# A change to a kernel

A Trainium2 kernel in raw Bass. Each change is traced through the code before it is run; then its result is given, and at the end why.

## The inputs

From the reference program:

~~~python
D_MODEL = 1024
BATCH = 1
SEQ = 256
DEPTH = 1
CHUNK = 64
D_RNN = 1280
H_RNN = 16
RNN_BLOCK = D_RNN // H_RNN
CONV_A = 4
LRU_C = 8.0
H_ATT = 16
HEAD_DIM = 64
D_ATT = H_ATT * HEAD_DIM
Q_BLOCK = 128
D_FF = 3 * D_MODEL
CONV_F = 3
N_BRANCH = 2
D_IN = 2 * D_RNN + 3 * D_ATT + H_ATT + N_BRANCH * D_MODEL
RMS_EPS = 1e-6
DEPTH_2 = 2
N_MIXERS = 2
N_A_LAYERS = (DEPTH_2 + 1) // 2
N_B_LAYERS = DEPTH_2 // 2
HGRN_EXPAND = 128
HGRN_HEADS = D_MODEL // HGRN_EXPAND
HGRN_FDIM = HGRN_HEADS * HGRN_EXPAND
HGRN_IDIM = D_MODEL // HGRN_HEADS
HGRN_CHUNK = 64
ATTN_HEADS = 8
ATTN_HEAD_DIM = D_MODEL // ATTN_HEADS
MOBA_BLOCK = 256
MOBA_TOPK = 3
MOBA_QCHUNK = 32
REL_BUCKETS = 32
REL_MAX_DISTANCE = 1024
D_FF_2 = -(-(8 * D_MODEL) // (3 * 256)) * 256
_drawn_inputs = setup_inputs
def setup_inputs(seed=0):
    out = dict(first_inputs(seed))
    for name, value in second_inputs(seed + 1).items():
        if name != "x":
            out[name + "_2"] = value
    return out
def setup_inputs(seed=0):
    import zlib
    import numpy as np
    out = dict(_drawn_inputs(seed))
    spreads = {}
    factors = {'b_rg_a': 8.0,
     'b_rg_x': 8.0,
     'b_merge': 8.0,
     'conv_f_b': 5.976,
     'norm_mix_2': 6.742,
     'norm_ffn_2': 4.567,
     'hgrn_lb_logits_2': 8.0,
     'hgrn_out_norm_2': 8.0,
     'final_norm_2': 2.832}
    for name, (base, spread) in spreads.items():
        noise = np.random.default_rng([zlib.crc32(name.encode()), seed]).standard_normal(out[name].shape)
        drawn = base * np.exp(spread * noise) if base else spread * noise
        out[name] = __import__('jax').numpy.asarray(drawn.astype(out[name].dtype))
    for name, factor in factors.items():
        out[name] = (out[name] * factor).astype(out[name].dtype)
    return out
~~~

## The kernel

This version passes the check below. Parts that the changes do not touch are left out, as marked.

~~~python
from contextlib import ExitStack
import concourse.bass as bass
from concourse import mybir
F32 = mybir.dt.float32
F32R = mybir.dt.float32r
I32 = mybir.dt.int32
ACT = mybir.ActivationFunctionType
ALU = mybir.AluOpType
AX = mybir.AxisListType
P = 128
S = 256
D = 1024
C = D // P
D_RNN = 1280
R = D_RNN // P
RNN_BLOCK = 80
H_FOX, DH_FOX = 16, 64
H_MOBA, DH_MOBA = 8, 128
BUCKETS = 32
F1 = 3 * D // P
# ... lines 21 to 23 left out
NEG = -1.0e30
TINY = 1.0e-18
BLK = 8
RING = 4
# ... lines 28 to 34 stand in the diff
PART, TILE = {}, {}
_p = _t = 0
for _name, _parts, _tiles in PHASES:
    PART[_name], TILE[_name] = _p, _t
# ... lines 39 to 43 left out
for _name, _n in [("mix_pre", C), ("mix_post", C), ("conv_w", 4 * R), ("conv_b", R), ("b_a", R), ("b_x", R),
                  ("lam", R), ("b_merge", 2 * C), ("ffn_pre", C), ("ffn_post", C), ("fconv_w", 3 * 2 * F1),
                  ("fconv_b", 2 * F1), ("norm_mix", 2 * C), ("norm_ffn", 2 * C), ("lb", 2 * C), ("out_norm", C),
# ... lines 47 to 50 left out
LEVELS, TAKEN = 8, 6
UNITS = 82
def build(nc, stream, par_d, x_d, wf_d, table_d, onehot_d, ident_d, mask_d, lmask_d, out_d):
    scr = nc.dram_tensor("bias_rows", [H_MOBA, P, EXT], F32, kind="Internal")
    row = nc.dram_tensor("bias_row", [H_MOBA, EXT], F32, kind="Internal")
    with ExitStack() as ctx:
# ... lines 57 to 60 left out
        raw = sb("raw", [P, RING, BLK * P])
        w_hi = sb("w_hi", [P, RING, BLK * P], F32R)
        w_lo = sb("w_lo", [P, RING, BLK * P], F32R)
        h_two = sb("h_two", [P, C, 2, S], F32R)
        u_two = sb("u_two", [P, F1, 2, S], F32R)
        F = sb("work", [P, UNITS, S])
# ... lines 67 to 77 left out
        bank = [ctx.enter_context(nc.psum_tensor(f"bank{i}", [P, 512], F32)) for i in range(8)]
# ... lines 79 to 81 left out
        u_hi, u_lo = u_two[:, :, 0, :], u_two[:, :, 1, :]
        X = F[:, 52:60, :]
        RSTD = F[:, 81, :]
        SQT, ACC, SQL = F[:, 24, :], F[:, 25, :], F[:, 26, :]
        M = F[:, 12:20, :]
        SQ, HT = F[:, 60:68, :], F[:, 32:40, :]
        ext = flat(F[0:H_MOBA, 60:62, :])[:, 0:EXT]
        onehot = flat(F[0:BUCKETS, 44:46, :])[:, 0:EXT]
        table = F[0:BUCKETS, 46, 0:H_MOBA]
        XA, GA, XC = F[:, 0:10, :], F[:, 0:10, :], F[:, 10:20, :]
        QZ = [F[:, 20:28, :], F[:, 52:60, :]]
        KZ, V = [F[:, 28:36, :], F[:, 44:52, :]], F[:, 36:44, :]
        WF_TWO = u_two[:, 2 * R + 2, :, :].rearrange("p z t -> p (z t)")[:, 0:3 * C * H_FOX].rearrange(
            "p (c z f) -> p c z f", c=C, z=3)
# ... lines 96 to 102 stand in the diff
        INP, OG = F[:, 32:40, :], F[:, 40:48, :]
        LM = flat(F[:, 48:51, :]).bitcast(I32).rearrange("p (l z j) -> p l z j", l=TAKEN, z=2)
        EB = [F[:, 0:8, :], F[:, 60:68, :]]
        PD = F[:, 68:76, :]
        PX = F[:, 76:80, :].rearrange("p u (z t) -> p (u z) t", z=2)
        ONES_ROW = F[:, 80, :]
        OH = F[:, 16:24, :]
        CK, LK = KK, OG
# ... lines 111 to 113 left out
        def units(u, start, dims):
            return bass.AP(tensor=F, offset=u * S + start, ap=[[UNITS * S, P]] + dims)
# ... lines 116 to 130 left out
        H_REV, RSTD_REV = u_two[:, 2 * C:3 * C, :, 0:P], F[:, 51, 0:P]
        h_turned, rstd_turned = sem("h_turned"), sem("rstd_turned")
        FG_T, CUM_T, KK_T, CK_T, QS_T, PD_T = (toks(x) for x in (FG, CUM, KK, CK, QS, PD))
        EB_T = [toks(x) for x in EB]
        MQ, MK, MV = F[:, 0:8, :], F[:, 8:16, :], F[:, 32:40, :]
        BIAS = flat(F[:, 68:80, :]).rearrange("p (h e) -> p h e", h=H_MOBA)
        def col(name, c=0):
            return par[:, COLS[name] + c:COLS[name] + c + 1]
        def dcol(name, e):
            return par[:, bass.ds(e + COLS[name], 1)]
# ... lines 141 to 146 left out
        part_done, evacuated = sem("part_done"), sem("evacuated")
# ... lines 148 to 162 left out
        tap_done, taps_done, xch_ready, xcl_ready = (
            sem(n) for n in ("tap_done", "taps_done", "xc_hi_ready", "xc_lo_ready"))
# ... lines 165 to 167 left out
        s_mm, s_evac, mx_done, negmax, exp_done, rsum_done, p_ready, pt_mm, pt_copied, pv_mm, y_hi, y_lo = (
# ... lines 169 to 171 left out
        pair_free, gate_ready, uh_ready, ul_ready = (
            sem(n) for n in ("pair_free", "gate_ready", "u_hi_ready", "u_lo_ready"))
# ... lines 174 to 181 left out
        u_conv, f_raw, q_ready, og_ready = sem("conv_tap_ready"), sem("forget_sigmoid"), sem("q_ready"), sem("og_ready")
# ... lines 183 to 191 left out
        def lin(i, m, c):
            return c if isinstance(i, int) else i * m + c
# ... lines 194 to 201 left out
        X_SRC = {"ffn": (x_ready, 0), "n0": (x_ready, C), "f0": (x_ready, 2 * C), "n1": (evacuated, TILE["down1"]),
                 "f1": (evacuated, TILE["mo"]), "final": (evacuated, TILE["down2"])}
        PAIR_SUMS = ["mix", "ffn", "n0"]
        POOL_SUMS = ["post", "post2", "o", "f0", "n1", "f1", "final"]
        LAST_BY_ACT = ["post", "post2", "final"]
# ... lines 207 to 215 stand in the diff
            _n += n_tiles
        HALVES = {"up1": 0, "up2": 2 * F2}
        H_COUNT = {n: 8 * i for i, n in enumerate(["mix", "ffn", "n0", "f0", "n1", "f1"])}
        @block.sync
        def _(sp):
            sp.dma_start(par[:, 0:C], par_d[:, 0:C]).then_inc(gain_in, 16)
            for n in range(RING):
                if n < 2:
                    half = slice(n * C // 2, (n + 1) * C // 2)
# ... lines 225 to 229 left out
            def load(i, c):
                sp.wait_ge(lo_ready, lin(i, RING, c) - RING + 1)
                src = (stream[bass.ds(lin(i, RING, c), 1), :, :].rearrange("o p f -> p (o f)")
                       if not isinstance(i, int) else stream[c])
                sp.dma_start(raw[:, c % RING, :], src).then_inc(landed[c % RING], 16)
            with sp.Fori(1, 1 + loops) as i:
# ... lines 236 to 240 left out
        def _(act):
            A = nc.scalar.activation
            def hi(i, m, c):
                if isinstance(i, int) and c >= PARTS:
                    return
                slot = c % RING
                act.wait_ge(landed[slot], lin(i, 16 * m // RING, 16 * (c // RING + 1)))
                A(w_hi[:, slot, :], raw[:, slot, :], ACT.Copy).then_inc(hi_ready, 1)
            def multiplied(c, i=0, m=0):
                act.wait_ge(part_done, lin(i, m, c + 1))
            def out_of(t):
                return bank[t % BANKS][:, 0:S]
            def low_half(t):
                A(LOW[:, t % BANKS, :], bank[t % BANKS][:, S:2 * S], ACT.Copy).then_inc(low_out, 1)
# ... lines 255 to 266 left out
            def split(norm, c):
# ... lines 268 to 271 left out
                A(h_hi[:, c, :], X[:, c, :], ACT.Copy, scale=col(NEXT[norm], GAIN0[norm] + c)).then_inc(hh_ready, 1)
# ... lines 273 to 277 left out
            for c in range(C):
                split("mix", c)
                if c % 4 == 3:
                    hi(0, 0, c // 4)
            for c in range(C):
# ... lines 283 to 288 stand in the diff
                for t in (2 * p, 2 * p + 1):
                    act.wait_ge(taps_done, t + 1)
# ... lines 291 to 304 stand in the diff
                if p >= 2:
                    conv_high(p - 2)
            def exponentials():
# ... lines 308 to 325 left out
            def token_pair(name, n, dst, scale):
                multiplied(PART[name] + n + 1)
                for tok in range(2):
                    src = out_of(TILE[name] + n + tok)
                    A(dst[:, 4 * tok + n // 2, :], src, ACT.Copy, scale=scale[:, tok:tok + 1]).then_inc(evacuated, 1)
                for j in range(2):
                    hi(0, 0, PART[name] + n + j + HI_AHEAD)
            act.wait_ge(col_ready, 1)
            for n in range(0, C, 2):
# ... lines 335 to 339 left out
                if n == 4:
                    logarithms()
                    A(touch, touch, ACT.Sigmoid)
            act.wait_ge(row_out, 16)
            for n in range(8):
                multiplied(PART["gates"] + n)
                m, g = n // 4, n // 2 % 2
                for j, o in enumerate(GATE_PARTS[n % 2]):
                    src = bank[4 + 2 * (n % 2) + j // 2][:, j % 2 * S:j % 2 * S + S]
                    dst, b = (IG, "b_x") if m == 0 else (RG, "b_a")
                    A(dst[:, 5 * g + o, :], src, ACT.Sigmoid, bias=col(b, 5 * g + o)).then_inc(gates_evac, 1)
# ... lines 351 to 358 left out
            for t in range(R):
                lru_decay(t)
                multiplied(PART["ga"] + t)
                A(GA[:, t, :], out_of(TILE["ga"] + t), ACT.Copy).then_inc(evacuated, 1)
# ... lines 363 to 369 left out
            def lru_out(t):
                act.wait_ge(ya_done, t + 1)
                A(u_hi[:, R + t, :], GA[:, t, :], ACT.Copy).then_inc(yah, 1)
# ... lines 373 to 378 left out
            def copy_pt(n):
# ... lines 380 to 382 left out
                A(att_pt[:, n % 2, :], bank[6][:, 0:EXT], ACT.Copy).then_inc(pt_copied, 1)
            def head_out(n, t):
                act.wait_ge(pv_mm, n + 1)
                A(u_hi[:, t, :], bank[7][:, 0:S], ACT.Copy).then_inc(y_hi, 1)
            def merge_gate(n):
                act.wait_ge(evacuated, TILE["sa"] + n + 1)
                dst = (SGA if n < C else SGB)[:, n % C, :]
                A(dst, dst, ACT.Sigmoid, bias=col("b_merge", n)).then_inc(sg_ready, 1)
            act.wait_ge(der_ready, 5)
            gates_done = 0
            for s in range(4 * C):
# ... lines 394 to 398 left out
                multiplied(PART["qk"] + s)
                hi(0, 0, PART["qk"] + s + HI_AHEAD)
# ... lines 401 to 405 left out
                if s == 1:
                    lru_gelu()
                if s == H_FOX + 3:
# ... lines 409 to 420 stand in the diff
                multiplied(PART["wo"] + t)
                if t == 0:
                    norm_tables()
                if t == C - 1:
                    A(SQL, out_of(TILE["wo"] + t), ACT.Square).then_inc(last_sq, 1)
                A(M[:, t, :], out_of(TILE["wo"] + t), ACT.Copy).then_inc(evacuated, 1)
                if t == C - 1:
                    rms("post")
                hi(0, 0, PART["wo"] + t + HI_AHEAD)
            for c in range(C):
                split("ffn", c)
# ... lines 432 to 443 stand in the diff
                    act.wait_ge(pair_free, lin(i, 2, p + 1))
# ... lines 445 to 451 stand in the diff
                    A(GB[:, p, :], YB[:, 2 * p, :], ACT.Gelu_apprx_tanh).then_inc(gate_ready, 1)
            up_tiles(0, first=True)
            with act.Fori(1, 2 * F1 // 4) as i:
                up_tiles(i)
            for j in range(F1):
                multiplied(PART["down"] + j)
                if j == F1 - 1:
                    A(SQL, out_of(TILE["down"] + j // 3), ACT.Square).then_inc(last_sq, 1)
                    act.wait_ge(evacuated, TILE["down"] + j // 3)
                    A(M[:, j // 3, :], out_of(TILE["down"] + j // 3), ACT.Copy).then_inc(evacuated, 1)
                elif j % 3 == 2:
                    low_half(TILE["down"] + j // 3)
                if j == 0:
                    norm_tables()
# ... lines 466 to 471 stand in the diff
            hi(0, 0, PART["hf"] + HI_AHEAD)
            rms("n0")
# ... lines 474 to 484 stand in the diff
                    A(CUM, FG, ACT.Ln).then_inc(logf_ready, 1)
                    A(LK, KK, ACT.Ln, bias=der[:, D_TINY:D_TINY + 1]).then_inc(logk_ready, 1)
                if t == 5:
                    A(later(U_EB[1], 1), later(U_KK, 1), ACT.Copy).then_inc(pair_keys, 1)
                act.wait_ge(evacuated, TILE["hq"] + t + 1)
                A(QS_T[:, :, t, :], QS_T[:, :, t, :], ACT.Silu).then_inc(q_ready, 1)
                multiplied(PART["hq"] + t)
                hi(0, 0, PART["hq"] + t + HI_AHEAD)
# ... lines 493 to 501 left out
            def take_wide(l):
                b = 2 ** l
                h = b // 2
                for g in range(2):
# ... lines 506 to 508 left out
                    for z in range(2):
                        for n in range(P // b):
                            rows = slice(n * b + z * h, n * b + z * h + h)
                            cols = slice(n * b + (1 - z) * h, n * b + (1 - z) * h + h)
                            last = A(PD_T[rows, z, 4 * g:4 * g + 4, cols], src[rows, z, :, n * h:(n + 1) * h], ACT.Copy)
                    last.then_inc(lev_sel, 1)
            def gate_tile(t):
                multiplied(PART["hg"] + t)
                hi(0, 0, PART["hg"] + t + HI_AHEAD)
            act.wait_ge(col_ready, 2)
            level_decay(2)
            for n in range(0, C, 2):
                token_pair("hi", n, INP, RCOL)
# ... lines 522 to 530 left out
            act.wait_ge(evacuated, TILE["hg"] + C - 2)
            A(OG[:, 0:C - 2, :], OG[:, 0:C - 2, :], ACT.Sigmoid).then_inc(og_ready, 1)
            gate_tile(6)
            for g in range(2):
                act.wait_ge(lev_mm, 2 * LEVELS + g + 1)
                A(PX[:, 4 * g:4 * g + 4, :], bank[4 + g][:, :].rearrange("p (h t) -> p h t", h=4),
                  ACT.Copy).then_inc(px_copied, 1)
            multiplied(PART["hg"] + 7)
            def head_out_hi(c):
                act.wait_ge(o_gated, c + 1)
                A(u_hi[:, c, :], OH[:, c, :], ACT.Copy).then_inc(oh_hi, 1)
# ... lines 542 to 545 left out
            act.wait_ge(evacuated, TILE["hg"] + C)
            A(OG[:, C - 2:C, :], OG[:, C - 2:C, :], ACT.Sigmoid).then_inc(og_ready, 1)
# ... lines 548 to 563 left out
            def swiglu(name):
                with act.Fori(0, 2 * F2 // 4) as i:
                    A(touch, touch, ACT.Silu)
                    for j in range(4):
                        multiplied(PART[name] + j, i, 4)
                        low_half(TILE[name] + j)
                        if j % 2:
                            act.wait_ge(evacuated, lin(i, 4, TILE[name] + j))
                            A(GB[:, j // 2, :], GR[:, j // 2, :], ACT.Silu).then_inc(gate_ready, 1)
# ... lines 573 to 610 left out
            for j in range(3 * C):
# ... lines 612 to 617 left out
                if j % 3 == 2:
                    c = j // 3
                    act.wait_ge(evacuated, TILE["down2"] + c + 1)
                    if c == C - 1:
                        A(SQL, X[:, c, :], ACT.Square).then_inc(last_sq, 1)
                    A(HT[:, c, :], X[:, c, :], ACT.Copy, scale=col("final", c)).then_inc(fin_scaled, 1)
# ... lines 624 to 631 left out
        def _(dve):
            v = nc.vector
            chain = Chain(dve, dve_step)
            def lo(i, m, c):
                if isinstance(i, int) and c >= PARTS:
                    return
                slot = c % RING
                dve.wait_ge(hi_ready, lin(i, m, c + 1))
                v.tensor_tensor(w_lo[:, slot, :], raw[:, slot, :], w_hi[:, slot, :].bitcast(F32),
                                ALU.subtract).then_inc(lo_ready, 1)
            def multiplied(c, i=0, m=0):
                dve.wait_ge(part_done, lin(i, m, c + 1))
            def out_of(t):
                return bank[t % BANKS][:, 0:S]
            def step(name, j):
                lo(0, 0, PART[name] + j + LO_AHEAD)
# ... lines 648 to 652 left out
            def h_low(norm, c):
                dve.wait_ge(hh_ready, H_COUNT[norm] + c + 1)
                v.scalar_tensor_tensor(out=h_lo[:, c, :], in0=X[:, c, :], scalar=col(NEXT[norm], GAIN0[norm] + c),
                                       in1=h_hi[:, c, :].bitcast(F32), op0=ALU.mult,
                                       op1=ALU.subtract).then_inc(hl_ready, 1)
            def normed(dst, t):
                v.tensor_tensor(dst, out_of(t), RSTD, ALU.mult).then_inc(evacuated, 1)
            def add_normed(norm, gain, n0, after):
                rstd(norm)
                def scaled(c, n):
                    dve.wait_ge(evacuated, TILE["wo" if norm == "post" else "down"] + c + n)
# ... lines 664 to 685 left out
            for c in range(C):
                h_low("mix", c)
                if c % 4 == 3:
                    lo(0, 0, c // 4)
# ... lines 690 to 695 stand in the diff
                l0, l1 = (par[:, COLS["lb"] + C * r:COLS["lb"] + C * r + C] for r in range(2))
                chain.wait(v.tensor_tensor(der[:, D_LB:D_LB + C], l0, l1, ALU.max))
                for r, l in enumerate((l0, l1)):
                    v.tensor_tensor(der[:, D_E + C * r:D_E + C * r + C], l, der[:, D_LB:D_LB + C],
                                    ALU.subtract).then_inc(der_ready, 1)
            def forget_weights():
# ... lines 702 to 705 left out
                v.tensor_tensor(WF_TWO[:, :, 2:3, :], w, WF_TWO[:, :, 0:1, :].bitcast(F32),
                                ALU.subtract).then_inc(wf_split, 1)
            def taps(p):
                pair = (2 * p, 2 * p + 1)
                for j in (1, 2, 3):
                    for t in pair:
                        if j == 1:
                            dve.wait_ge(xc_tap, t + 1)
                        else:
                            dve.wait_ge(tap_step, 4 * p + 2 * (j - 2) + t % 2 + 1)
                        ins = v.scalar_tensor_tensor(out=XC[:, t, j:S], in0=XA[:, t, 0:S - j],
                                                     scalar=col("conv_w", (3 - j) * R + t), in1=XC[:, t, j:S],
                                                     op0=ALU.mult, op1=ALU.add)
                        ins.then_inc(taps_done if j == 3 else tap_step, 1)
            for p in range(R // 2):
                for t in (2 * p, 2 * p + 1):
# ... lines 722 to 728 stand in the diff
                    columns(1)
# ... lines 730 to 736 stand in the diff
                chain.wait(v.tensor_scalar(der[:, D_NSP:D_NSP + R], lam, -1.0, 0.0, ALU.mult, ALU.max))
                chain.wait(v.tensor_tensor(der[:, D_SP:D_SP + R], der[:, D_SP:D_SP + R], der[:, D_NSP:D_NSP + R],
                                           ALU.add))
# ... lines 740 to 749 left out
            def forget_sums():
                dve.wait_ge(f_ln, 1)
                z, az = att_s[0:H_FOX, 0, 0:S], att_s[0:H_FOX, 1, 0:S]
                chain.wait(v.tensor_scalar(z, z, 0.0, None, ALU.min))
                chain.wait(v.tensor_tensor(az, az, z, ALU.subtract))
# ... lines 755 to 771 stand in the diff
                if n == 0:
                    forget_sums()
                if n == 4:
# ... lines 775 to 779 left out
            def lru_scan(t):
                dve.wait_ge(b_done, t + 1)
                v.tensor_tensor_scan(XC[:, t, :], RG[:, t, :], IG[:, t, :], 0.0, ALU.mult,
                                     ALU.add).then_inc(scan_done, 1)
            def lru_lo(t):
                dve.wait_ge(yah, t + 1)
                v.tensor_tensor(u_lo[:, R + t, :], GA[:, t, :], u_hi[:, R + t, :].bitcast(F32),
                                ALU.subtract).then_inc(yal, 1)
# ... lines 788 to 802 left out
            def head_low(t, count):
                dve.wait_ge(y_hi, count)
                v.tensor_tensor(u_lo[:, t, :], bank[7][:, 0:S], u_hi[:, t, :].bitcast(F32),
                                ALU.subtract).then_inc(y_lo, 1)
# ... lines 807 to 815 left out
            for t in range(R):
                step("ga", t)
# ... lines 818 to 824 left out
            dve.wait_ge(evacuated, TILE["qk"])
            dve.wait_ge(k_zero, 2)
            dve.wait_ge(qz_one, 2)
            for s in range(4 * C):
                if 0 <= s - 6 < H_FOX and s % 2:
                    head_low((s - 6) // 2, (s - 6) // 2 + 1)
                step("qk", s)
                if 0 <= s - 3 < H_FOX:
                    probabilities(s - 3)
                for t in SCANS.get(s, []):
                    lru_scan(t)
                for t in SCANS.get(s - 3, []):
                    lru_lo(t)
                multiplied(PART["qk"] + s)
                t = s // 2 % C
                if s >= 2 * C:
                    normed((SGA if s < 3 * C else SGB)[:, s % C, :], TILE["qk"] + s)
                elif s % 2:
                    for o in (0, DH_FOX):
                        rows = slice(o, o + DH_FOX)
                        ins = v.tensor_tensor(KZ[o // DH_FOX][rows, t, :], out_of(TILE["qk"] + s)[rows, :], RSTD[rows, :],
                                              ALU.mult)
                    ins.then_inc(evacuated, 1)
                else:
                    for o in (0, DH_FOX):
                        rows = slice(o, o + DH_FOX)
                        ins = v.scalar_tensor_tensor(out=QZ[o // DH_FOX][rows, t, :], in0=out_of(TILE["qk"] + s)[rows, :],
                                                     scalar=DH_FOX ** -0.5, in1=RSTD[rows, :], op0=ALU.mult,
                                                     op1=ALU.mult)
                    ins.then_inc(evacuated, 1)
                if s == 0:
                    lru_gain(R - 1)
                if 0 <= s - 2 < H_FOX:
                    fox_shift(s - 2)
# ... lines 859 to 879 stand in the diff
                step("wo", t)
            dve.wait_ge(x_back, 16)
            add_normed("post", "mix_post", 0, "ffn")
            def up_pair(i, p, first=False, second=False):
                pair = (2 * p, 2 * p + 1)
                for j in pair:
                    multiplied(PART["up"] + j, i, 4)
                    normed(UB[:, j, :], TILE["up"] + j)
                if not second:
                    lo(i, 4, PART["up"] + (2 if first else pair[0]) + LO_AHEAD)
                for j in pair:
                    dve.wait_ge(u_conv, lin(i, 4, j + 1))
                    v.scalar_tensor_tensor(out=YB[:, j, 1:S], in0=UB[:, j, 0:S - 1],
                                           scalar=dcol("fconv_w", lin(i, 4, 2 * F1 + j)), in1=YB[:, j, 1:S],
                                           op0=ALU.mult, op1=ALU.add).then_inc(tap_done, 1)
                for j in pair:
                    dve.wait_ge(tap_done, lin(i, 4, j + 1))
                    v.scalar_tensor_tensor(out=YB[:, j, 2:S], in0=UB[:, j, 0:S - 2],
                                           scalar=dcol("fconv_w", lin(i, 4, j)), in1=YB[:, j, 2:S],
                                           op0=ALU.mult, op1=ALU.add).then_inc(taps_done, 1)
                if not second:
                    lo(i, 4, PART["up"] + (3 if first else pair[1]) + LO_AHEAD)
            step("up", 0)
            step("up", 1)
            rstd("ffn")
            up_pair(0, 0, first=True)
            up_pair(0, 1, second=True)
# ... lines 907 to 914 stand in the diff
                    v.tensor_tensor(M[:, t, :], out_of(TILE["down"] + t), LOW[:, (TILE["down"] + t) % BANKS, :],
                                    ALU.add).then_inc(evacuated, 1)
            add_normed("post2", "ffn_post", C, "n0")
            def gate_key(t):
                dve.wait_ge(f_raw, t + 1)
                f = FG_T[:, :, t, :]
# ... lines 921 to 924 left out
            def normed_halves(dst, c, t):
                v.tensor_tensor(dst[:, 0, c, :], out_of(t)[:, 0:P], RSTD[:, 0:P], ALU.mult)
                v.tensor_tensor(dst[:, 1, c, ::-1], out_of(t)[:, P:S], RSTD[:, P:S], ALU.mult).then_inc(evacuated, 1)
            step("hf", 0)
            step("hf", 1)
            rstd("n0")
            for t in range(C):
# ... lines 932 to 939 stand in the diff
                normed_halves(QS_T, t, TILE["hq"] + t)
                step("hq", t)
                if t == 0:
# ... lines 943 to 950 left out
                for c in {2: [0, 1], 3: [2], 4: [3], 5: [4, 5], 6: [6], 7: [7]}.get(t, []):
# ... lines 952 to 954 left out
            def args_later(l):
                v.tensor_tensor(packed_queries(U_EB[l % 2], l), later(U_CUM, l), middle(U_CUM, l),
                                ALU.subtract).then_inc(arg_ready, 1)
            def args_earlier(l):
                v.tensor_tensor(packed_keys(U_EB[l % 2], l), middle(U_CUM, l), early(U_CK, l),
                                ALU.subtract).then_inc(arg_ready, 1)
            def level_args(l):
                dve.wait_ge(lev_mm, 2 * (l - 1))
                if l == LEVELS:
                    v.tensor_tensor(EB_T[0][:, 0, :, :], CUM_T[:, 0, :, P - 1:P].to_broadcast([P, C, P]),
                                    CK_T[:, 0, :, :], ALU.subtract).then_inc(arg_ready, 1)
# ... lines 966 to 968 left out
            def level_queries(l):
                dve.wait_ge(dec_ready, l - 1)
                up, q = ((EB_T[0][:, 1, :, :], QS_T[:, 1, :, :]) if l == LEVELS else
                         (packed_queries(U_EB[l % 2], l), later(U_QS, l)))
                v.tensor_tensor(up, up, q, ALU.mult).then_inc(x_up, 1)
# ... lines 974 to 998 left out
            v.tensor_tensor(CK, CUM, LK, ALU.subtract).then_inc(ck_ready, 1)
# ... lines 1000 to 1003 left out
            for l in range(3, LEVELS + 1):
# ... lines 1005 to 1010 left out
                if l >= 7:
                    dve.wait_ge(evacuated, TILE["hg"])
# ... lines 1013 to 1026 left out
            def head_lo(c):
                dve.wait_ge(oh_hi, c + 1)
                v.tensor_tensor(u_lo[:, c, :], OH[:, c, :], u_hi[:, c, :].bitcast(F32),
                                ALU.subtract).then_inc(oh_lo, 1)
# ... lines 1031 to 1037 left out
            for t in range(C):
# ... lines 1039 to 1048 left out
                dve.wait_ge(evacuated, TILE["ho"] + t + 1)
# ... lines 1050 to 1053 left out
            def add_branch(name, per, norm):
                for j in range(per * C):
# ... lines 1056 to 1059 left out
                    if j % per == per - 1:
# ... lines 1061 to 1066 left out
                        v.tensor_tensor(X[:, t, :], X[:, t, :], out_of(TILE[name] + t), ALU.add).then_inc(evacuated, 1)
                if norm != "final":
                    h_low(norm, C - 1)
            def swiglu(name, norm, pairs0):
                step(name, 0)
                rstd(norm)
                def pair_tile(i, j, first=False):
                    if j % 2 == 0:
                        dve.wait_ge(pair_free, lin(i, 2, pairs0 + j // 2 + 1))
# ... lines 1076 to 1082 left out
                    v.tensor_tensor(dst, dst, RSTD, ALU.mult).then_inc(evacuated, 1)
# ... lines 1084 to 1105 left out
            dve.wait_ge(evacuated, TILE["mqk"])
# ... lines 1107 to 1133 left out
        def _(pool):
# ... lines 1135 to 1151 left out
            for t in range(R):
                pool.wait_ge(xch_ready, t + 1)
                g.tensor_tensor(u_lo[:, t, :], XC[:, t, :], u_hi[:, t, :].bitcast(F32),
                                ALU.subtract).then_inc(xcl_ready, 1)
            pool.wait_ge(ext_ready, 1)
            pool.dma_start(bass.AP(tensor=row, offset=0, ap=[[EXT, H_MOBA], [1, EXT]]), ext).then_inc(row_out, 16)
# ... lines 1158 to 1171 left out
            for t in range(R):
# ... lines 1173 to 1176 left out
                pool.wait_ge(evacuated, TILE["ga"] + t + 1)
# ... lines 1178 to 1187 left out
            pool.dma_start(bass.AP(tensor=scr, offset=0, ap=[[P * EXT, H_MOBA], [EXT, P], [1, EXT]]),
                           bass.AP(tensor=row, offset=0, ap=[[EXT, H_MOBA], [0, P], [1, EXT]])).then_inc(ext_out, 16)
# ... lines 1190 to 1194 left out
            for pair in range(2):
                g.memset(PB[:, pair, 0:1], 0.0).then_inc(pair_free, 1)
# ... lines 1197 to 1208 left out
                            ins.then_inc(acc_ready, 1)
            def products(i, pair, pairs0, tiles_ready, t0):
                pool.wait_ge(gate_ready, lin(i, 2, pairs0 + pair + 1))
# ... lines 1212 to 1218 stand in the diff
            def swiglu(name, pairs0):
                with pool.Fori(0, F2 // 2) as i:
# ... lines 1221 to 1229 stand in the diff
                g.tensor_copy(H_REV[:, c, :, :], h_two[:, c, :, P:S][:, :, ::-1]).then_inc(h_turned, 1)
            pool.wait_ge(rstd_ready, NORMS["n0"] + 1)
            g.tensor_copy(RSTD_REV, RSTD[:, P:S][:, ::-1]).then_inc(rstd_turned, 1)
# ... lines 1233 to 1244 left out
            swiglu("up1", F1)
            pool.wait_ge(ext_out, 16)
            for j, (a, e) in enumerate([(0, P), (P, EXT)]):
                pool.dma_start(BIAS[:, :, a:e], bass.AP(tensor=scr, offset=255 - P * j,
# ... lines 1249 to 1251 left out
            swiglu("up2", F1 + F2)
# ... lines 1253 to 1258 left out
        def _(pe):
            mm = nc.tensor.matmul
            def three(t, slot, b, r_two, start, stop, wide=False):
                s = slice(b * P, (b + 1) * P)
                if wide:
                    pair, own = bank[t % BANKS][:, :], bank[t % BANKS][:, 0:S]
                    both = r_two.rearrange("p z t -> p (z t)")
                    if not stop:
                        mm(pair, w_hi[:, slot, s], both, start=start, stop=False)
                    last = mm(own, w_lo[:, slot, s], r_two[:, 0, :], start=False, stop=False)
                    if stop:
                        last = mm(pair, w_hi[:, slot, s], both, start=False, stop=True)
                    return last
                out = bank[t % BANKS][:, 0:S] if isinstance(t, int) else t
# ... lines 1273 to 1275 left out
            def free_bank(i, m, t):
                if t >= BANKS or not isinstance(i, int):
                    pe.wait_ge(evacuated, lin(i, m, t - BANKS + 1))
# ... lines 1279 to 1288 left out
            def tiles(c, t, n, x_two=h_two, wide=False):
                with pe.Fori(0, n // 4) as i:
                    for j in range(4):
                        tile(i, c + j, t + j, x_two, wide=wide)
# ... lines 1293 to 1376 left out
            def down(name, KT, n0):
                for j in range(24):
# ... lines 1379 to 1382 left out
                    for b in range(min(BLK, KT - BLK * (j % 3))):
                        k = BLK * (j % 3) + b
                        if j < 3:
                            pe.wait_ge(ul_ready, n0 + k + 1)
# ... lines 1387 to 1400 left out
                tile(0, PART["xa"] + t, TILE["xa"] + t)
# ... lines 1402 to 1437 left out
            def transposes(n):
# ... lines 1439 to 1442 left out
                for j in range(3):
                    ks = slice(j * P, (j + 1) * P)
                    last = nc.tensor.transpose(bank[6][:, ks], att_s[:, b, ks], ident[:, :])
                last.then_inc(pt_mm, 1)
            def fox_scores(h):
                t, out = h // 2, bank[4 + h % 2]
                pe.wait_ge(evacuated, TILE["qk"] + 2 * t + 2)
# ... lines 1450 to 1461 left out
            def fox_values(t):
                pe.wait_ge(pt_copied, 2 * t + 2)
                if t >= 1:
                    pe.wait_ge(y_lo, t)
# ... lines 1466 to 1480 left out
            for s in range(3 * C):
                tile(0, PART["qk"] + s, TILE["qk"] + s)
                if 0 <= s - 4 < H_FOX:
                    transposes(s - 4)
                if 0 <= s - 2 < H_FOX:
                    fox_scores(s - 2)
# ... lines 1487 to 1492 stand in the diff
                    if b == 0:
                        pe.wait_ge(lo_ready, PART["pa"] + n + 1)
                    if t == 0:
                        pe.wait_ge(yal, k + 1)
                    if k == 0:
                        free_bank(0, 0, TILE["pa"] + t)
# ... lines 1499 to 1506 stand in the diff
            stat("post")
            keep_clock(14)
            after_branch("ffn", "up", 2 * F1)
            down("down", F1, 0)
            stat("post2")
            keep_clock(14)
            after_branch("n0", "hf", 2 * C)
# ... lines 1514 to 1542 left out
            def hi_tile(n, tok):
                token_tile(PART["hi"], TILE["hi"], n, tok, rev=tok == 1)
# ... lines 1545 to 1596 left out
            def moba_scores(h):
                out = bank[4 + h % 2]
                pe.wait_ge(evacuated, TILE["mqk"] + 2 * h + 2)
# ... lines 1600 to 1602 left out
            def moba_values(h):
                pe.wait_ge(y_lo, C + h)
# ... lines 1605 to 1616 left out
            def first(t, blocks):
# ... lines 1618 to 1642 left out
def kernel(**inputs):
# ... lines 1644 to 1647 left out
    def parts_of(w):
        k, n = w.shape
        per = -(-k // (BLK * P))
        out = np.zeros((n // P, per, P, BLK, P), np.float32)
        for j in range(per):
            rows = w[j * BLK * P:(j + 1) * BLK * P]
            kb = rows.shape[0] // P
            out[:, j, :, :kb, :] = rows.reshape(kb, P, n // P, P).transpose(2, 1, 0, 3)
        return out.reshape(-1, P, BLK * P)
    def packed(w):
        k, n = w.shape
        b = w.reshape(k // P, P, n // P, P).transpose(2, 0, 1, 3).reshape(-1, BLK, P, P)
        return b.transpose(0, 2, 1, 3).reshape(-1, P, BLK * P)
    def gate_parts(w):
        out = np.zeros((2, 2, P, BLK, P), np.float32)
        for g in range(2):
            dense = np.zeros((5 * P, 5 * P), np.float32)
            for h in range(8):
                s = slice(h * RNN_BLOCK, (h + 1) * RNN_BLOCK)
                dense[s, s] = w[8 * g + h]
            for n, tiles in enumerate(GATE_PARTS):
                blocks = [(f, o) for o in tiles for f in GATE_IN[o]]
                for b, (f, o) in enumerate(blocks):
                    out[g, n, :, b, :] = dense[f * P:(f + 1) * P, o * P:(o + 1) * P]
        return out.reshape(4, P, BLK * P)
# ... lines 1673 to 1677 left out
    xa, ga, q, k, v, f, sa, sb_ = (w_in[:, o[i]:o[i + 1]] for i in range(8))
    hq, hf, hi_, hg = (a["hgrn_w_in_2"][0][:, i * D:(i + 1) * D] for i in range(4))
    mq, mk, mv = (a["moba_w_in_2"][0][:, i * D:(i + 1) * D] for i in range(3))
# ... lines 1681 to 1687 stand in the diff
        parts_of(mv), parts_of(paired(np.concatenate([mq, mk], axis=1))), parts_of(a["moba_w_out_2"][0]),
        parts_of(paired(a["ffn_w13_2"][1])), parts_of(a["ffn_w2_2"][1])])
    assert stream.shape[0] == PARTS
# ... lines 1691 to 1710 left out
    for l in range(TAKEN):
        b = 2 ** max(l, 1)
        h = b // 2
        for z in range(2):
            q = np.array([n * b + i + (h if (l > 0) != (z == 1) else 0) for n in range(P // b) for i in range(h)])[None, :]
            same = s // b == q // b
            later_keys.append(s == q if l == 0 else same if l == 1 else same & ((s // h) % 2 == z))
# ... lines 1718 to 1729 left out
~~~

## The check

Each version is built for the chip and then run in the instruction-level simulator with its race detector on. The run must end, and the outputs must be finite and agree with the reference within bounds. A version can fail by a data race, a semaphore race, a deadlock, NaN or inf, wrong values, a read of memory that it has not written, or a refusal by the build. The simulator fills memory that was never written with NaN and refuses most reads of bytes that still belong to an earlier tile. The race detector takes semaphore waits and drains, with what follows from them, as order. Queue order serves between TensorE's matmuls and transposes, except in the row-tile case below; on another engine it does not order a compute instruction's write after an earlier compute instruction's read, whatever the distance. It also counts as data races, when nothing orders them, two engines on one PSUM bank and 32-partition quadrant, reads included; two matmuls from different row tiles of one tiling mode into one bank and quadrant; and two Pool instructions in which different Q7 cores both read or both write the same 16 partitions, the cores being counted from each operand's start partition. A wait on an engine's compute instruction covers its earlier compute instructions. Most reads of SBUF or PSUM bytes last written under another tensor's name are refused, padding included.

## Change 1, to the kernel above

~~~diff
--- before.py
+++ after.py
@@ -28,7 +28,7 @@
 BANKS = 4
 HI_AHEAD, LO_AHEAD = 4, 3
 PHASES = [("xa", R, R), ("v", C, C), ("gates", 8, 0), ("ga", R, R), ("qk", 2 * C, 2 * C), ("sa", C, C), ("sb", C, C),
-          ("pa", R, C), ("pb", C, C), ("wo", C, C), ("up", 2 * F1, 2 * F1), ("down", F1, C),
+          ("pb", C, C), ("pa", R, C), ("wo", C, C), ("up", 2 * F1, 2 * F1), ("down", F1, C),
           ("hf", C, C), ("hq", C, C), ("hi", C, C), ("hg", C, C), ("ho", C, C),
           ("up1", 2 * F2, 2 * F2), ("down1", 24, C), ("mv", C, C), ("mqk", 2 * C, 2 * C), ("mo", C, C),
           ("up2", 2 * F2, 2 * F2), ("down2", 24, C)]
@@ -96,7 +96,7 @@
         CUM_ROW = [KZ[0][DH_FOX:DH_FOX + 1, :, :], KZ[1][0:1, :, :]]
         SGA, SGB = F[:, 44:52, :], F[:, 52:60, :]
         RG, IG, ASQ = F[:, 60:70, :], F[:, 70:80, :], att_pt[:, :, 0:S]
-        PRA, PRB = F[:, 70:78, :], F[:, 0:8, :]
+        PRA, PRB = F[:, 70:78, :], F[:, 28:36, :]
         LOW = F[:, 27:31, :]
         UB, YB, GB, PB, GR = F[:, 0:4, :], F[:, 4:8, :], F[:, 8:10, :], F[:, 10:12, :], F[:, 0:2, :]
         FG, CUM, KK, QS = F[:, 0:8, :], F[:, 8:16, :], F[:, 16:24, :], F[:, 24:32, :]
@@ -207,9 +207,10 @@
         NEXT = {"mix": "mix_pre", "ffn": "ffn_pre", "n0": "norm_mix", "f0": "norm_ffn", "n1": "norm_mix",
                 "f1": "norm_ffn"}
         GAIN0 = {"mix": 0, "ffn": 0, "n0": 0, "f0": 0, "n1": C, "f1": C}
+        PA_PARTS = [range((R * t - 1) // BLK + 1 if t else 0, (R * t + R - 1) // BLK + 1) for t in range(C)]
         SCANS = {}
         for t in range(R):
-            SCANS.setdefault(H_FOX + 5 + (2 * t + 1) // 3, []).append(t)
+            SCANS.setdefault(H_FOX + 5 + 3 * t // 2, []).append(t)
         LOW_BEFORE, _n = {}, 0
         for name, n_tiles in (("down", C - 1), ("up1", 2 * F2), ("down1", C - 1), ("up2", 2 * F2), ("down2", C - 1)):
             LOW_BEFORE[name] = _n
@@ -283,6 +284,9 @@
                 A(SQ[:, c, :], X[:, c, :], ACT.Square).then_inc(sq_ready, 1)
                 if c % 4 == 3:
                     hi(0, 0, 2 + c // 4)
+            for t in range(2):
+                multiplied(PART["xa"] + t)
+                hi(0, 0, PART["xa"] + t + HI_AHEAD)
             rms("mix")
             act.wait_ge(par_in, 16)
             def conv_high(p):
@@ -291,14 +295,14 @@
                     A(u_hi[:, t, :], XC[:, t, :], ACT.Copy).then_inc(xch_ready, 1)
             for p in range(R // 2):
                 pair = (2 * p, 2 * p + 1)
-                multiplied(PART["xa"] + 2 * p)
-                hi(0, 0, PART["xa"] + 2 * p + HI_AHEAD)
+                for t in pair:
+                    if t >= 2:
+                        multiplied(PART["xa"] + t)
+                        hi(0, 0, PART["xa"] + t + HI_AHEAD)
                 for t in pair:
                     act.wait_ge(evacuated, TILE["xa"] + t + 1)
                     A(XC[:, t, :], XA[:, t, :], ACT.Identity, scale=col("conv_w", 3 * R + t),
                       bias=col("conv_b", t)).then_inc(xc_tap, 1)
-                multiplied(PART["xa"] + 2 * p + 1)
-                hi(0, 0, PART["xa"] + 2 * p + 1 + HI_AHEAD)
                 if p == 2:
                     act.wait_ge(ext_mm, 1)
                     A(ext, bank[5][0:H_MOBA, 0:EXT], ACT.Copy).then_inc(ext_ready, 1)
@@ -409,12 +413,15 @@
                     lru_root()
                 for t in SCANS.get(s - 2, []):
                     lru_out(t)
-            for t in range(R):
-                multiplied(PART["pa"] + t)
-                hi(0, 0, PART["pa"] + t + HI_AHEAD)
             for t in range(C):
                 multiplied(PART["pb"] + t)
                 hi(0, 0, PART["pb"] + t + HI_AHEAD)
+                for k in SCANS.get(4 * C + t - 2, []):
+                    lru_out(k)
+            for t in range(C):
+                for n in PA_PARTS[t]:
+                    multiplied(PART["pa"] + n)
+                    hi(0, 0, PART["pa"] + n + HI_AHEAD)
                 act.wait_ge(merged, t + 1)
                 A(h_hi[:, t, :], PRA[:, t, :], ACT.Copy).then_inc(mh, 1)
             for t in range(C):
@@ -432,12 +439,13 @@
             multiplied(PART["up"])
             hi(0, 0, PART["up"] + HI_AHEAD)
             rms("ffn")
-            multiplied(PART["up"] + 1)
-            hi(0, 0, PART["up"] + 1 + HI_AHEAD)
+            for j in (1, 2):
+                multiplied(PART["up"] + j)
+                hi(0, 0, PART["up"] + j + HI_AHEAD)
             def up_tiles(i, first=False):
                 A(touch, touch, ACT.Gelu_apprx_tanh)
                 for p in range(2):
-                    if not (first and p == 0):
+                    if not first:
                         multiplied(PART["up"] + 2 * p, i, 4)
                         hi(i, 4, PART["up"] + 2 * p + HI_AHEAD)
                     act.wait_ge(evacuated, lin(i, 4, TILE["up"] + 2 * p + 2))
@@ -445,7 +453,7 @@
                     for j in (2 * p, 2 * p + 1):
                         A(YB[:, j, :], UB[:, j, :], ACT.Identity, scale=dcol("fconv_w", i * 4 + (2 * 2 * F1 + j)),
                           bias=dcol("fconv_b", i * 4 + j)).then_inc(u_conv, 1)
-                    if not (first and p == 0):
+                    if p == 1 or not first:
                         multiplied(PART["up"] + 2 * p + 1, i, 4)
                         hi(i, 4, PART["up"] + 2 * p + 1 + HI_AHEAD)
                     act.wait_ge(taps_done, lin(i, 4, R + 2 * p + 1))
@@ -466,6 +474,9 @@
                 if j == F1 - 1:
                     rms("post2")
                 hi(0, 0, PART["down"] + j + HI_AHEAD)
+                if j == 0:
+                    act.wait_ge(pair_free, 2 + F1)
+                    A(u_hi[:, F1 - 1, :], PB[:, 1, :], ACT.Copy).then_inc(uh_ready, 1)
             for c in range(C):
                 split("n0", c)
             multiplied(PART["hf"])
@@ -474,11 +485,11 @@
             multiplied(PART["hf"] + 1)
             hi(0, 0, PART["hf"] + 1 + HI_AHEAD)
             for t in range(C):
-                act.wait_ge(evacuated, TILE["hf"] + t + 1)
-                A(FG_T[:, :, t, :], FG_T[:, :, t, :], ACT.Sigmoid).then_inc(f_raw, 1)
                 if t >= 2:
                     multiplied(PART["hf"] + t)
                     hi(0, 0, PART["hf"] + t + HI_AHEAD)
+                act.wait_ge(evacuated, TILE["hf"] + t + 1)
+                A(FG_T[:, :, t, :], FG_T[:, :, t, :], ACT.Sigmoid).then_inc(f_raw, 1)
             for t in range(C):
                 if t == 2:
                     act.wait_ge(k_ready, C)
@@ -690,6 +701,7 @@
             lo(0, 0, 2)
             step("xa", 0)
             step("xa", 1)
+            step("xa", 2)
             rstd("mix")
             dve.wait_ge(par_in, 16)
             def stage_parameters():
@@ -722,7 +734,7 @@
                     multiplied(PART["xa"] + t)
                     normed(XA[:, t, :], TILE["xa"] + t)
                 if p >= 1:
-                    step("xa", 2 * p + 1)
+                    lo(0, 0, 2 * p + 5)
                 if p == 2:
                     forget_weights()
                 if p == 3:
@@ -730,7 +742,7 @@
                 if p >= 1:
                     taps(p - 1)
                 if 2 * p + 2 < R:
-                    step("xa", 2 * p + 2)
+                    lo(0, 0, 2 * p + 6)
             def parameters():
                 lam = par[:, COLS["lam"]:COLS["lam"] + R]
                 dve.wait_ge(sp_ln, 1)
@@ -755,17 +767,20 @@
                 chain.wait(v.memset(z, 1.0))
                 v.tensor_tensor_scan(ncum[:, :], z, az, 0.0, ALU.mult, ALU.add).then_inc(cum_ready, 1)
             for n in range(C):
-                step("v", n)
+                if n >= 1:
+                    step("v", n)
                 if n == 0:
                     dve.wait_ge(f_mm, 1)
                     for k in range(2):
                         rows = slice(32 * k, 32 * k + H_FOX)
                         v.tensor_tensor(att_s[0:H_FOX, k, 0:S], bank[7][rows, 0:S], RSTD[rows, :],
                                         ALU.mult).then_inc(f_part, 1)
-                    taps(R // 2 - 1)
+                if n == 1:
                     dve.wait_ge(f_part, 2)
                     v.tensor_tensor(att_s[0:H_FOX, 0, 0:S], att_s[0:H_FOX, 0, 0:S], att_s[0:H_FOX, 1, 0:S],
                                     ALU.add).then_inc(f_normed, 1)
+                if n == 2:
+                    taps(R // 2 - 1)
                     stage_parameters()
             for n in range(8):
                 step("gates", n)
@@ -859,21 +874,24 @@
                     maxima(s - 2)
             dve.wait_ge(sg_ready, 2 * C)
             for t in range(C):
-                last = (R * t + R - 1) // BLK
-                for n in range((R * t - 1) // BLK + 1 if t else 0, last + 1):
-                    step("pa", n)
-                multiplied(PART["pa"] + last)
-                v.tensor_tensor(PRA[:, t, :], out_of(TILE["pa"] + t), SGA[:, t, :], ALU.mult).then_inc(evacuated, 1)
+                step("pb", t)
+                for k in SCANS.get(4 * C + t, []):
+                    lru_scan(k)
+                for k in SCANS.get(4 * C + t - 3, []):
+                    lru_lo(k)
+                multiplied(PART["pb"] + t)
+                v.tensor_tensor(PRB[:, t, :], out_of(TILE["pb"] + t), SGB[:, t, :], ALU.mult).then_inc(evacuated, 1)
             def merged_low(t):
                 dve.wait_ge(mh, t + 1)
                 v.tensor_tensor(h_lo[:, t, :], PRA[:, t, :], h_hi[:, t, :].bitcast(F32), ALU.subtract).then_inc(ml, 1)
             for t in range(C):
-                step("pb", t)
+                for n in PA_PARTS[t]:
+                    step("pa", n)
                 if t >= 1:
                     merged_low(t - 1)
-                multiplied(PART["pb"] + t)
-                v.tensor_tensor(PRB[:, t, :], out_of(TILE["pb"] + t), SGB[:, t, :], ALU.mult).then_inc(evacuated, 1)
-                dve.wait_ge(evacuated, TILE["pb"] + t + 1)
+                multiplied(PART["pa"] + PA_PARTS[t][-1])
+                v.tensor_tensor(PRA[:, t, :], out_of(TILE["pa"] + t), SGA[:, t, :], ALU.mult).then_inc(evacuated, 1)
+                dve.wait_ge(evacuated, TILE["pa"] + t + 1)
                 v.tensor_tensor(PRA[:, t, :], PRA[:, t, :], PRB[:, t, :], ALU.add).then_inc(merged, 1)
             merged_low(C - 1)
             for t in range(C):
@@ -907,8 +925,17 @@
             with dve.Fori(1, 2 * F1 // 4) as i:
                 up_pair(i, 0)
                 up_pair(i, 1)
+            dve.wait_ge(gate_ready, F1)
+            dve.wait_ge(taps_done, R + 2 * F1)
+            dve.wait_ge(pair_free, 1 + F1)
+            v.tensor_tensor(PB[:, 1, :], GB[:, 1, :], YB[:, 3, :], ALU.mult).then_inc(pair_free, 1)
             for j in range(F1):
                 step("down", j)
+                if j == 0:
+                    dve.wait_ge(uh_ready, F1)
+                    dve.wait_ge(ul_ready, F1 - 1)
+                    v.tensor_tensor(u_lo[:, F1 - 1, :], PB[:, 1, :], u_hi[:, F1 - 1, :].bitcast(F32),
+                                    ALU.subtract).then_inc(ul_ready, 1)
                 t = j // 3
                 if j % 3 == 2 and t < C - 1:
                     dve.wait_ge(low_out, LOW_BEFORE["down"] + t + 1)
@@ -932,8 +959,8 @@
                 multiplied(PART["hf"] + t)
                 normed_halves(FG_T, t, TILE["hf"] + t)
                 if t >= 1:
-                    if t + 1 < C:
-                        step("hf", t + 1)
+                    if t != 2:
+                        step("hf", max(t, 2))
                     gate_key(t - 1)
             for t in range(C):
                 multiplied(PART["hq"] + t)
@@ -1212,7 +1239,8 @@
                 pool.wait_ge(tiles_ready, lin(i, 4, t0 + 2 * pair + 2))
                 g.tensor_tensor(PB[:, pair, :], GB[:, pair, :], YB[:, 2 * pair + 1, :], ALU.mult).then_inc(pair_free, 1)
                 pool.wait_ge(pair_free, lin(i, 2, 2 + pairs0 + pair + 1))
-                dst_h, dst_l = u_hi[:, bass.ds(i * 2 + pair, 1), :], u_lo[:, bass.ds(i * 2 + pair, 1), :]
+                at = slice(i * 2 + pair, i * 2 + pair + 1) if isinstance(i, int) else bass.ds(i * 2 + pair, 1)
+                dst_h, dst_l = u_hi[:, at, :], u_lo[:, at, :]
                 g.tensor_copy(dst_h, PB[:, pair:pair + 1, :]).then_inc(uh_ready, 1)
                 pool.wait_ge(uh_ready, lin(i, 2, pairs0 + pair + 1))
                 g.tensor_tensor(dst_l, PB[:, pair:pair + 1, :], dst_h.bitcast(F32), ALU.subtract).then_inc(ul_ready, 1)
@@ -1221,9 +1249,10 @@
                     for pair in range(2):
                         products(i, pair, pairs0, evacuated, TILE[name])
             squares("post", M, evacuated, TILE["wo"])
-            with pool.Fori(0, F1 // 2) as i:
+            with pool.Fori(0, F1 // 2 - 1) as i:
                 for pair in range(2):
                     products(i, pair, 0, taps_done, R)
+            products(F1 // 2 - 1, 0, 0, taps_done, R)
             squares("post2", M, evacuated, TILE["down"])
             for c in range(C):
                 pool.wait_ge(hl_ready, H_COUNT["n0"] + c + 1)
@@ -1487,6 +1516,8 @@
                 if 0 <= s - 5 < H_FOX and s % 2 == 0:
                     fox_values((s - 6) // 2)
             tiles(PART["sb"], TILE["sb"], C)
+            pe.wait_ge(y_lo, C)
+            tiles(PART["pb"], TILE["pb"], C, u_two)
             for t in range(C):
                 for k in range(R):
                     n, b = divmod(R * t + k, BLK)
@@ -1499,8 +1530,6 @@
                     last = three(TILE["pa"] + t, (PART["pa"] + n) % RING, b, u_two[:, R + k, :, :], k == 0, k == R - 1)
                     if b == BLK - 1:
                         last.then_inc(part_done, 1)
-            pe.wait_ge(y_lo, C)
-            tiles(PART["pb"], TILE["pb"], C, u_two)
             tile(0, PART["wo"], TILE["wo"], low=ml)
             for t in range(1, C):
                 tile(0, PART["wo"] + t, TILE["wo"] + t)
@@ -1681,7 +1710,7 @@
     stream = np.concatenate([
         parts_of(xa), parts_of(v), gate_parts(a["w_rg_x"][0]), gate_parts(a["w_rg_a"][0]), parts_of(ga),
         parts_of(paired(np.concatenate([q, k], axis=1))), parts_of(sa), parts_of(sb_),
-        packed(a["w_proj_a"][0]), parts_of(a["w_proj_b"][0]),
+        parts_of(a["w_proj_b"][0]), packed(a["w_proj_a"][0]),
         parts_of(a["w_out"][0]), parts_of(paired(a["w_up"][0])), parts_of(a["w_down"][0]),
         parts_of(hf), parts_of(hq), parts_of(hi_), parts_of(hg), parts_of(a["hgrn_w_out_2"][0]),
         parts_of(paired(a["ffn_w13_2"][0])), parts_of(a["ffn_w2_2"][0]),
~~~

### Trace

1. Hunks in order.
 - PHASES: "pb" now precedes "pa"; PART and TILE shift.
 - PRB moves from units 0:8 to 28:36.
 - PA_PARTS is added; SCANS is spread out.
 - ACT xa: `hi` calls for parts 4 and 5 move ahead of `rms("mix")`; the others come before the `evacuated` waits.
 - ACT pb/pa: swapped, `lru_out` continues into pb, `merged`/`mh` move to pa.
 - ACT up: part 2 is taken early.
 - ACT down: new copy of PB[:, 1] to u_hi[:, 23] (uh_ready).
 - ACT hf: `hi` before the sigmoid.
 - DVE xa, v: `lo` calls one earlier; `taps(4)` and `stage_parameters` move to n == 2, f_normed to n == 1.
 - DVE pb/pa: swapped, late scans inside pb.
 - DVE down: new product into PB[:, 1] (pair_free) and new u_lo[:, 23] (ul_ready).
 - DVE hf: step order.
 - Pool `products`: static index form; loop shortened to `F1 // 2 - 1`, then `products(F1 // 2 - 1, 0, 0, taps_done, R)`.
 - PE and host stream: pb before pa.

2. PHASES and stream. xa 0-9, v 10-17, gates 18-25, ga 26-35, qk 36-51, sa 52-59, sb 60-67, pb 68-75, pa 76-85, wo 86. `packed(w_proj_a)` has 10 x 8 blocks over 8, which is 10 parts, and follows 8 parts of w_proj_b; this matches. TILE: pb 60-67, pa 68-75, wo 76 as before. PE issues pb first, in agreement. Closed.

3. PRB at 28:36 lies over KZ[0]. Can PE still be reading KZ[0]? `pe.wait_ge(y_lo, C)` precedes the pb tiles, and DVE waits `multiplied(PART["pb"] + t)` before writing PRB; a wait on an engine's compute instruction covers its earlier compute instructions, so the score matmuls are done. LOW (27:31) is next written in down, after `merged`. GA at 0:8 is still in use in pb, which explains the move. Closed.

4. SCANS: t = 0..9 fall at 21, 22, 24, 25, 27, 28, 30, 31, 33, 34. The s loop ends at 31, so scans 8 and 9 fall at pb t = 1 and 2. `lru_out` at `4 * C + t - 2` gives 6, 7, 8, 9 at t = 0, 1, 3, 4; `lru_lo` at `4 * C + t - 3` gives 6, 7, 8, 9 at t = 1, 2, 4, 5. All ten occur once, in order. PRA (70:78 over IG) is first written in the pa phase, after `lru_lo(9)`, whose chain through yah and ya_done covers the scans. Closed.

5. PA_PARTS: [0,1], [2], [3], [4], [5,6], [7], [8], [9]. DVE t = 0 needs hi of pa 3 (issued at pb 7) and pa 4 (after multiplied pa 0, before ACT waits `merged` 1). At t = 4, lo pa 9 needs hi after multiplied pa 5, which ACT reaches before `merged` 5. `merged_low(t - 1)` waits mh t, which ACT gives after merged t. No cycle; the last hi is wo 3.

6. xa chain of `lo`: 0, 1, 2, 3, 4, 5, then 6 (p = 0), 7, 8, 9, 10, 11, 12, 13 (p = 4); v 1 continues at 14. lo 6 needs hi 6, issued at ACT p = 1 after multiplied 2, and ACT p = 0 needs only evacuated 2, given earlier by DVE. lo 8, 10 and 12 follow the same way. Closed as far as printed.

7. v: f_normed now follows lo 14, which needs hi 14 from `token_pair("v", 0)`. Whether ACT waits for f_normed or for `taps(4)` before that pair stands in lines 308-325 and 335-339, which are left out; no finding either way.

8. up: ACT issues hi for up 4; then 5 and 6; then 7 inside p = 1 of the first trip. PE tile up 2 needs lo up 2, done by `step("wo", 7)` (7 + 3 = up + 2). DVE lo 3, 4, 5, 6, then 7 at trip 1. No cycle.

9. Pool's gated products, F1 = 24. `Fori(0, 11)` covers pairs 0 to 21 with a register i. Middle trip i = 5, pair 0: gate_ready lin(5, 2, 1) = 11, pair_free 13; these are right. The added call passes the Python int 11. The helper is
 `return c if isinstance(i, int) else i * m + c`,
so an int i contributes nothing. The waits of `products(11, 0, 0, taps_done, R)` become:
 - gate_ready >= 1, where pair 22 needs 23;
 - taps_done >= R + 2 = 12, where 44 + 12 = 56 is needed;
 - pair_free >= 3, where 25 is needed;
 - uh_ready >= 1, where 23 is needed.
 Only the addresses use 11: `at = slice(22, 23)` is correct.

10. Does anything else order this last call after its operands? The preceding Pool work is pair 21 (trip 10, pair 1), which waited gate_ready 22 and taps_done lin(10, 4, 14) = 54. That covers the gate of pair 21 and tiles up to index 43. Pair 22 reads GB[:, 0, :] and YB[:, 1, :] of trip 11, tiles 44 and 45. ACT writes GB[:, 0] for trip 11 with `A(GB[:, p, :], YB[:, 2 * p, :], ACT.Gelu_apprx_tanh).then_inc(gate_ready, 1)`, the 23rd increment, after `pair_free` lin(11, 2, 1) = 23, which is reached once pair 20's product is done. It also writes YB[:, 1] by Identity, and DVE adds taps to it. All of these may run while Pool is free to start `g.tensor_tensor(PB[:, pair, :], GB[:, pair, :], YB[:, 2 * pair + 1, :], ALU.mult)`. No later wait on Pool stands between. Nothing in the semaphores puts ACT's 23rd gate write before Pool's read, or the read before the write.

11. Could the static call happen to be ordered the other way, with ACT waiting for pair 22's product before writing? ACT needs pair_free 23 for p = 0 and 24 for p = 1; the product of pair 22 supplies the 25th, so no. The accesses are concurrent on every schedule. Values would be wrong too: Pool may multiply pair 20's stale GB and YB.

12. The PB read-back and residual: `pool.wait_ge(pair_free, 3)` passes at once, so Pool's copy from PB[:, 0] and the subtraction after it also lack a wait on their producers. The Trainium skill's GPSIMD page says consecutive Pool instructions are no barrier between the Q7 cores; same partitions keep one core here, so this is secondary to step 10.

13. The new DVE share waits gate_ready 24, taps_done 10 + 48 = 58 and pair_free 25 (2 memsets + 23 products), then writes PB[:, 1]; ACT waits 26; DVE waits uh_ready 24 and ul_ready 23. Counts agree with 23 Pool pairs plus one. PB, GB and u are SBUF and the operands are legal. DVE's wait does not repair Pool's early read.

14. hf steps: DVE t = 1 gives step 2, t = 2 none, then step t for 3 to 7; each part once. ACT takes multiplied before the sigmoid, adding no dependence on the sigmoid. Closed.

15. Weighing: the reordering and moved buffers hold where printed; the hidden v lines leave a small chance of an earlier stall. The certain fault is the static `products` call, whose waits lose 11 * m and so leave Pool's reads of GB[:, 0] and YB[:, 1] unordered with ACT's and DVE's writes. The race detector should report this as a data race ahead of any comparison of values.

Verdict before the run: it fails with a data race (chance of passing: 3 in 100).

### Result

The version failed with a data race.

~~~text
RaceCondition: Single-core race (core 0)
READ(work) without proper synchronization with prior op WRITE(work) which is Pool instruction #169, but this READ is only synchronized with Pool instructions through #167.
Prior Instruction I-4155 :  PL TensorTensor wait:S[taps_done]>=12 out=[dt.float32@work_set+2560:[[20992, 128], [1, 256]]] in=[dt.float32@work_set+2048:[[20992, 128], [1, 256]], dt.float32@work_set+1280:[[20992, 128], [1, 256]]] op=AluOpType.mult  update:S[pair_free]++1
Current Instruction I-4157 :  PL TensorCopy wait:S[pair_free]>=3 out=[dt.float32r@u_two_set+11264:[[12288, 128], [1, 256]]] in=[dt.float32@work_set+2560:[[20992, 128], [1, 256]]]  update:S[u_hi_ready]++1
~~~

## Trying a fix

Steps 9 and 12 found it: `taps_done>=12` and `pair_free>=3` belong to pair 22, so #169's product is uncovered before I-4157. The call must carry 22 and R + 44. ACT's 24th `uh_ready` must also follow Pool's 23rd, lest Pool's corrected wait count it.

~~~diff
--- before.py
+++ after.py
@@ -477,4 +477,5 @@
                 if j == 0:
                     act.wait_ge(pair_free, 2 + F1)
+                    act.wait_ge(uh_ready, F1 - 1)
                     A(u_hi[:, F1 - 1, :], PB[:, 1, :], ACT.Copy).then_inc(uh_ready, 1)
             for c in range(C):
@@ -1253,5 +1254,5 @@
                 for pair in range(2):
                     products(i, pair, 0, taps_done, R)
-            products(F1 // 2 - 1, 0, 0, taps_done, R)
+            products(F1 // 2 - 1, 0, F1 - 2, taps_done, R + 2 * F1 - 4)
             squares("post2", M, evacuated, TILE["down"])
             for c in range(C):
~~~

The static call now waits `gate_ready` 23, `taps_done` 56, `pair_free` 25 and `uh_ready` 23, while `i` still addresses slot 22. ACT's added wait needs only Pool's copy, which waits for nothing that ACT issues afterwards, so no cycle arises. DVE's `pair_free` increment already follows 25, and its `ul_ready` increment follows 23. The remaining risk is a second fault in left-out lines, such as the reordered v phase or the reload of X. Chance of passing: 82 in 100.

The patched version passed the check.

The pass confirms the corrected call and the added ACT wait together; neither was run alone, so the `uh_ready` half rests on the code, and the patched version was not run on a chip. It is a cure that keeps the whole change. It gives up the overlap of ACT's copy of `PB[:, 1, :]` with Pool's copy of pair 22. `products` still drops an integer `i` from its counts, so another such call needs offsets worked out for its own index.

## Why change 1 failed

The check's rule decides the case: on Pool, queue order does not stand in for a semaphore wait. Before the change the loop ran all twelve trips with a register index, so `lin` kept its `i * m` term, and Pool alone gave the printed increments of `uh_ready` in this phase. For the second counter, where every increment adds 1, the rule is that an increment which Pool's own wait did not count is safe only when ordered after that wait or after the increments it counted.

On a chip, the overview page says engines run independently without a semaphore, so stale GB or YB could be multiplied (not run). The reported pair alone stays within each core's partitions, where the GPSIMD page describes no harm.

The trace in hindsight. The trace's forecast of a data race was right, and step 9 decided it: `an int i contributes nothing`. Step 12 is false for this check where it calls the `PB` copy `secondary`: the message names exactly that read. Step 15 expected the report on GB and YB; no run shows that pair, though the cause is shared and the patched version has the proper waits for it. Step 13 stopped at `Counts agree` and did not ask whether ACT's `uh_ready` increment could meet Pool's own wait; the patched version guards that too. Step 7 rested on left-out lines; under this check the pass settles it, since the patched version keeps those edits.

To carry over. When a looped helper is peeled into a call with a Python integer, evaluate every wait through the index helper for that integer, not only the addresses. Where a second engine joins a counter, also check whose increment can meet each wait.
